# Attention scores: both key ranges of a head packed side by side, each query/key half contracted over its own 64 partitions into its own PSUM bank

A Trainium2 kernel in Tile, reviewed for correctness before it was run.

## The reference

~~~python
import math
import jax, jax.numpy as jnp
from jax import lax
import numpy as np
D_MODEL = 1024
BATCH = 1
SEQ = 256
DEPTH = 4
N_MIXERS = 3
N_A = (DEPTH + 2) // 3
N_B = (DEPTH + 1) // 3
N_C = DEPTH // 3
CONV_KERNEL = 31
DA_HEADS = 8
DA_HEAD_DIM = 64
Q_BLOCK = 128
GMLP_FFN = 6 * D_MODEL
GMLP_HALF = GMLP_FFN // 2
GMLP_GROUPS = 4
CHUNK = 128
FFN_DIM = ((8 * D_MODEL // 3 + 127) // 128) * 128
FFN_CONV = 3
ALPHA = (2 * DEPTH) ** 0.25
BETA = (8 * DEPTH) ** -0.25
LN_EPS = 1e-5
RMS_EPS = 1e-5
kernel_name = "hybrid_conv_diffattn_gmlp_deepnorm"
def layer_norm(x, g, b):
    xf = x.astype(jnp.float32)
    mu = jnp.mean(xf, axis=-1, keepdims=True)
    var = jnp.mean(jnp.square(xf - mu), axis=-1, keepdims=True)
    y = (xf - mu) * lax.rsqrt(var + LN_EPS) * g.astype(jnp.float32) + b.astype(jnp.float32)
    return y.astype(x.dtype)
def causal_dwconv(x, w, b):
    k_width, ch = w.shape
    y = lax.conv_general_dilated(
        x, w[:, None, :].astype(x.dtype), window_strides=(1,),
        padding=[(k_width - 1, 0)],
        dimension_numbers=("NWC", "WIO", "NWC"),
        feature_group_count=ch)
    return y + b
def conformer_conv(x, w_in, b_in, w_dw, b_dw, ln_g, ln_b, w_out, b_out):
    h = x @ w_in + b_in
    a, g = jnp.split(h, 2, axis=-1)
    h = a * jax.nn.sigmoid(g)
    h = causal_dwconv(h, w_dw, b_dw)
    h = jax.nn.silu(layer_norm(h, ln_g, ln_b))
    return h @ w_out + b_out
def diff_attention(x, w_qkv, lq1, lk1, lq2, lk2, subln_g, w_o, lambda_init):
    bsz, seq, _ = x.shape
    f32 = jnp.float32
    qkv = x @ w_qkv
    q, k, v = jnp.split(qkv, 3, axis=-1)
    q = q.reshape(bsz, seq, DA_HEADS, 2, DA_HEAD_DIM)
    k = k.reshape(bsz, seq, DA_HEADS, 2, DA_HEAD_DIM)
    v = v.reshape(bsz, seq, DA_HEADS, 2 * DA_HEAD_DIM)
    lam = (jnp.exp(jnp.sum(lq1.astype(f32) * lk1.astype(f32)))
           - jnp.exp(jnp.sum(lq2.astype(f32) * lk2.astype(f32))) + lambda_init)
    n_blk = seq // Q_BLOCK
    q_blocks = jnp.moveaxis(
        q.reshape(bsz, n_blk, Q_BLOCK, DA_HEADS, 2, DA_HEAD_DIM), 1, 0)
    k_pos = jnp.arange(seq)
    scale = DA_HEAD_DIM ** -0.5
    def attend(args):
        qb, blk = args
        s = jnp.einsum("bqhcd,bkhcd->bhcqk", qb, k,
                       preferred_element_type=f32) * scale
        q_pos = blk * Q_BLOCK + jnp.arange(Q_BLOCK)
        mask = k_pos[None, :] <= q_pos[:, None]
        p = jax.nn.softmax(jnp.where(mask, s, -jnp.inf), axis=-1)
        a = p[:, :, 0] - lam * p[:, :, 1]
        return jnp.einsum("bhqk,bkhe->bqhe", a.astype(v.dtype), v)
    o = lax.map(attend, (q_blocks, jnp.arange(n_blk)))
    o = jnp.moveaxis(o, 0, 1).reshape(bsz, seq, DA_HEADS, 2 * DA_HEAD_DIM)
    of = o.astype(f32)
    of = (of * lax.rsqrt(jnp.mean(of * of, axis=-1, keepdims=True) + RMS_EPS)
          * subln_g.astype(f32) * (1.0 - lambda_init))
    return of.astype(x.dtype).reshape(bsz, seq, DA_HEADS * 2 * DA_HEAD_DIM) @ w_o
def chunked_gmlp(x, w_in, b_in, ln_g, ln_b, w_s, b_s, w_out, b_out):
    bsz, seq, _ = x.shape
    z = jax.nn.gelu(x @ w_in + b_in, approximate=False)
    u, v = jnp.split(z, 2, axis=-1)
    v = layer_norm(v, ln_g, ln_b)
    v = v.reshape(bsz, seq // CHUNK, CHUNK, GMLP_GROUPS, GMLP_HALF // GMLP_GROUPS)
    tril = jnp.tril(jnp.ones((CHUNK, CHUNK), dtype=bool))
    w = jnp.where(tril[None], w_s, jnp.zeros_like(w_s))
    sv = jnp.einsum("gts,bnsgc->bntgc", w, v) + b_s.T[:, :, None]
    out = u * sv.reshape(bsz, seq, GMLP_HALF)
    return out @ w_out + b_out
def conv_ffn(x, w_up, b_up, w_dw, b_dw, w_down, b_down):
    h = x @ w_up + b_up
    h = causal_dwconv(h, w_dw, b_dw)
    g, val = jnp.split(h, 2, axis=-1)
    return (jax.nn.silu(g) * val) @ w_down + b_down
def _normal(k, shape, scale):
    return jax.random.normal(k, shape, jnp.float32) * scale
def setup_inputs(seed: int = 0) -> dict:
    key = jax.random.key(seed)
    ks = iter(jax.random.split(key, 48))
    D = D_MODEL
    F = FFN_DIM
    qkv_w = 3 * DA_HEADS * 2 * DA_HEAD_DIM
    attn_w = DA_HEADS * 2 * DA_HEAD_DIM
    return {
        "x": _normal(next(ks), (BATCH, SEQ, D), 1.0),
        "a_w_in": _normal(next(ks), (N_A, D, 2 * D), D ** -0.5),
        "a_b_in": _normal(next(ks), (N_A, 2 * D), 0.01),
        "a_w_dw": _normal(next(ks), (N_A, CONV_KERNEL, D), CONV_KERNEL ** -0.5),
        "a_b_dw": _normal(next(ks), (N_A, D), 0.01),
        "a_ln_g": 1.0 + _normal(next(ks), (N_A, D), 0.01),
        "a_ln_b": _normal(next(ks), (N_A, D), 0.01),
        "a_w_out": _normal(next(ks), (N_A, D, D), BETA * D ** -0.5),
        "a_b_out": _normal(next(ks), (N_A, D), 0.01),
        "b_w_qkv": _normal(next(ks), (N_B, D, qkv_w), D ** -0.5),
        "b_lq1": _normal(next(ks), (N_B, DA_HEAD_DIM), 0.1),
        "b_lk1": _normal(next(ks), (N_B, DA_HEAD_DIM), 0.1),
        "b_lq2": _normal(next(ks), (N_B, DA_HEAD_DIM), 0.1),
        "b_lk2": _normal(next(ks), (N_B, DA_HEAD_DIM), 0.1),
        "b_subln_g": 1.0 + _normal(next(ks), (N_B, 2 * DA_HEAD_DIM), 0.01),
        "b_w_o": _normal(next(ks), (N_B, attn_w, D), BETA * attn_w ** -0.5),
        "c_w_in": _normal(next(ks), (N_C, D, GMLP_FFN), D ** -0.5),
        "c_b_in": _normal(next(ks), (N_C, GMLP_FFN), 0.01),
        "c_ln_g": 1.0 + _normal(next(ks), (N_C, GMLP_HALF), 0.01),
        "c_ln_b": _normal(next(ks), (N_C, GMLP_HALF), 0.01),
        "c_w_s": _normal(next(ks), (N_C, GMLP_GROUPS, CHUNK, CHUNK), CHUNK ** -0.5),
        "c_b_s": 1.0 + _normal(next(ks), (N_C, GMLP_GROUPS, CHUNK), 0.01),
        "c_w_out": _normal(next(ks), (N_C, GMLP_HALF, D), BETA * GMLP_HALF ** -0.5),
        "c_b_out": _normal(next(ks), (N_C, D), 0.01),
        "f_w_up": _normal(next(ks), (DEPTH, D, 2 * F), D ** -0.5),
        "f_b_up": _normal(next(ks), (DEPTH, 2 * F), 0.01),
        "f_w_dw": _normal(next(ks), (DEPTH, FFN_CONV, 2 * F), FFN_CONV ** -0.5),
        "f_b_dw": _normal(next(ks), (DEPTH, 2 * F), 0.01),
        "f_w_down": _normal(next(ks), (DEPTH, F, D), BETA * F ** -0.5),
        "f_b_down": _normal(next(ks), (DEPTH, D), 0.01),
        "ln_mix_g": 1.0 + _normal(next(ks), (DEPTH, D), 0.01),
        "ln_mix_b": _normal(next(ks), (DEPTH, D), 0.01),
        "ln_ffn_g": 1.0 + _normal(next(ks), (DEPTH, D), 0.01),
        "ln_ffn_b": _normal(next(ks), (DEPTH, D), 0.01),
    }
def reference(x,
              a_w_in, a_b_in, a_w_dw, a_b_dw, a_ln_g, a_ln_b, a_w_out, a_b_out,
              b_w_qkv, b_lq1, b_lk1, b_lq2, b_lk2, b_subln_g, b_w_o,
              c_w_in, c_b_in, c_ln_g, c_ln_b, c_w_s, c_b_s, c_w_out, c_b_out,
              f_w_up, f_b_up, f_w_dw, f_b_dw, f_w_down, f_b_down,
              ln_mix_g, ln_mix_b, ln_ffn_g, ln_ffn_b):
    for i in range(DEPTH):
        kind = i % N_MIXERS
        j = i // N_MIXERS
        if kind == 0:
            y = conformer_conv(x, a_w_in[j], a_b_in[j], a_w_dw[j], a_b_dw[j],
                               a_ln_g[j], a_ln_b[j], a_w_out[j], a_b_out[j])
        elif kind == 1:
            lambda_init = 0.8 - 0.6 * math.exp(-0.3 * i)
            y = diff_attention(x, b_w_qkv[j], b_lq1[j], b_lk1[j], b_lq2[j], b_lk2[j],
                               b_subln_g[j], b_w_o[j], lambda_init)
        else:
            y = chunked_gmlp(x, c_w_in[j], c_b_in[j], c_ln_g[j], c_ln_b[j],
                             c_w_s[j], c_b_s[j], c_w_out[j], c_b_out[j])
        x = layer_norm(ALPHA * x + y, ln_mix_g[i], ln_mix_b[i])
        f = conv_ffn(x, f_w_up[i], f_b_up[i], f_w_dw[i], f_b_dw[i],
                     f_w_down[i], f_b_down[i])
        x = layer_norm(ALPHA * x + f, ln_ffn_g[i], ln_ffn_b[i])
    return x
_first_inputs = setup_inputs
def setup_inputs(seed=0):
    import zlib
    import numpy as np
    out = dict(_first_inputs(seed))
    spreads = {}
    factors = {'a_b_in': 8.0,
     'a_b_dw': 8.0,
     'a_ln_g': 8.0,
     'a_ln_b': 8.0,
     'a_b_out': 6.321,
     'b_lq1': 8.0,
     'b_lq2': 4.482,
     'b_subln_g': 8.0,
     'c_b_in': 8.0,
     'c_ln_g': 8.0,
     'c_ln_b': 8.0,
     'c_b_s': 8.0,
     'c_b_out': 8.0,
     'f_b_up': 8.0,
     'f_b_dw': 8.0,
     'f_b_down': 4.432,
     'ln_mix_b': 2.726,
     'ln_ffn_b': 2.673}
    for name, (base, spread) in spreads.items():
        noise = np.random.default_rng([zlib.crc32(name.encode()), seed]).standard_normal(out[name].shape)
        drawn = base * np.exp(spread * noise) if base else spread * noise
        out[name] = __import__('jax').numpy.asarray(drawn.astype(out[name].dtype))
    for name, factor in factors.items():
        out[name] = (out[name] * factor).astype(out[name].dtype)
    return out
_narrow_inputs = setup_inputs
def setup_inputs(seed=0):
    out = dict(_narrow_inputs(seed))
    wider = {'a_ln_g': 4.06,
     'a_ln_b': 3.99,
     'b_lq1': 4.46,
     'b_subln_g': 6.51,
     'c_ln_g': 12.0,
     'c_ln_b': 12.0,
     'c_b_s': 9.79}
    for name, times in wider.items():
        mean = out[name].mean()
        out[name] = (mean + times * (out[name] - mean)).astype(out[name].dtype)
    return out
_drawn_inputs = setup_inputs
def setup_inputs(seed=0):
    import zlib
    import numpy as np
    out = dict(_drawn_inputs(seed))
    spreads = {}
    factors = {'b_lq1': 8.0, 'b_lq2': 8.0, 'b_lk2': 8.0}
    for name, (base, spread) in spreads.items():
        noise = np.random.default_rng([zlib.crc32(name.encode()), seed]).standard_normal(out[name].shape)
        drawn = base * np.exp(spread * noise) if base else spread * noise
        out[name] = __import__('jax').numpy.asarray(drawn.astype(out[name].dtype))
    for name, factor in factors.items():
        out[name] = (out[name] * factor).astype(out[name].dtype)
    return out
~~~

## The kernel before

This version passed the check below.

Parts that the change does not touch are left out, as marked.

~~~python
import math
from contextlib import ExitStack
import concourse.bass as bass
import concourse.tile as tile
from concourse import mybir
from concourse.masks import make_identity
from concourse._compat import with_exitstack
F32 = mybir.dt.float32
F32R = mybir.dt.float32r
BF16 = mybir.dt.bfloat16
AF = mybir.ActivationFunctionType
ALU = mybir.AluOpType
AX = mybir.AxisListType
P = 128
D = 1024
T = 256
KT = D // P
DEPTH = 4
F = 2816
NPAIR = F // 256
KW = 31
PAD = KW - 1
HEADS = 8
HALF = 3072
ALPHA = (2 * DEPTH) ** 0.25
EPS = 1e-5
GROUPS = ((6, 6, 7, 7), (6, 6, 6, 7))
COPIES = (("VAAVAAVAAVAAVAAA", "AAAAAAAAAAAAAAAA", "VAAAVAAAVAAAVAAA", "VAGVAVAVGVAVAVGA"),
          ("VVAVAVAVVAVAVAVA", "VAAAAAAAAAAAAAAA", "VAAAAVAAAAVAAAAA", "VAGVAVAVGVAVAVGA"))
GMIN, GMAX = min(map(min, GROUPS)), max(map(max, GROUPS))
@with_exitstack
def trunk(ctx: ExitStack, tc: tile.TileContext, ins, out):
    nc = tc.nc
    pe, dve, act, pool = nc.tensor, nc.vector, nc.scalar, nc.gpsimd
    const = ctx.enter_context(tc.tile_pool(name="const", bufs=1))
    wpool = ctx.enter_context(tc.tile_pool(name="wpool", bufs=4))
    vecs = ctx.enter_context(tc.tile_pool(name="vecs", bufs=1))
    small = ctx.enter_context(tc.tile_pool(name="small", bufs=8))
    accp = ctx.enter_context(tc.tile_pool(name="accp", bufs=1, space=bass.MemoryType.PSUM))
    mmp = ctx.enter_context(tc.tile_pool(name="mmp", bufs=4, space=bass.MemoryType.PSUM))
    ident = const.tile([P, P], F32, name="ident")
    make_identity(nc, ident)
    ident4 = const.tile([P, 32], F32, name="ident4")
    for q in range(4):
        pool.tensor_copy(ident4[32 * q:32 * q + 32, :], ident[32 * q:32 * q + 32, 32 * q:32 * q + 32])
    neghalf = const.tile([P, 1], F32, name="neghalf")
    pool.memset(neghalf, -0.5)
    def bank():
        return mmp.tile([P, 512], F32, name="mm", tag="mm")
    def acc_bank(t, h):
        return accp.tile([P, 512], F32, name=f"acc{t}{h}", tag=f"acc{t}{h}")
# ... lines 52 to 54 left out
    def load(src, a, b, parts=1):
        raw = wpool.tile([P, a, b], F32, name="raw", tag="raw")
# ... lines 57 to 60 left out
    def halves(raw, a, b, parts=1, low_after=None):
        hi = wpool.tile([P, 2048 // b, b], F32R, name="whi", tag="whi")[:, 0:a, :]
        lo = wpool.tile([P, 2048 // b, b], F32R, name="wlo", tag="wlo")[:, 0:a, :]
# ... lines 64 to 75 left out
    def cols(w, c0, n=256, k0=0, kn=KT):
        return w[k0 * P:(k0 + kn) * P, c0:c0 + n].rearrange("(k p) n -> p k n", p=P)
    def unit_cols(w, c0, n=256, k0=0, kn=KT, parts=1):
        return halves(load(cols(w, c0, n, k0, kn), kn, n), kn, n, parts)
    def unit_rows(w, k0, parts=1):
        return halves(load(w[k0 * P:(k0 + 2) * P, :].rearrange("(k p) n -> p k n", p=P), 2, D), 2, D, parts)
    def split(dst_h, dst_l, raw):
# ... lines 83 to 88 left out
    def bcast(vec, n, name, pool_=None, bufs=None):
        t = (pool_ or vecs).tile([P, n], F32, name=name, tag=name, bufs=bufs)
        nc.sync.dma_start(out=t, in_=vec.rearrange("(o n) -> o n", o=1).broadcast_to([P, n]))
        return t
    def row_tile():
        return vecs.tile([P, P], F32, name="prow", tag="prow", bufs=6)
    def load_rows(srcs):
# ... lines 96 to 100 left out
        return tiles
    def to_cols(dst, tiles, ps=None):
        n0 = 0
        ps = ps or bank()
# ... lines 105 to 108 left out
    def rstd_of(var, eps, scale=1.0):
        ve = small.tile([P, 1], F32, name="ve")
        dve.tensor_scalar(out=ve, in0=var, scalar1=scale, scalar2=eps, op0=ALU.mult, op1=ALU.add)
        rs = small.tile([P, 1], F32, name="rs")
        pool.tensor_tensor(out=rs, in0=ve, in1=neghalf, op=ALU.pow)
        return rs
    def moments(st):
        mv = small.tile([P, 2], F32, name="mv")
        dve.bn_aggr(out=mv, in_=st)
        return mv, rstd_of(mv[:, 1:2], EPS)
    xa = [const.tile([P, D], F32, name=f"xa{t}") for t in range(2)]
    xT = const.tile([P, 2, KT, P], F32, name="xT")
    xT_s = const.tile([P, 2, 2, KT, P], F32R, name="xT_s")
    xT_h, xT_l = xT_s[:, 0], xT_s[:, 1]
    xT_hl = xT_s.rearrange("p s t k n -> p (s t) k n")
    def to_channels(t, lv, between=None):
        for q in range(2):
            ps = bank() if t == 0 else acc_bank(0, q)
# ... lines 127 to 147 left out
    def layer_norm(t, acc, lv):
        x = xa[t]
        st = small.tile([P, 2, 6], F32, name="bnst")
# ... lines 151 to 179 left out
    def proj_cols_wide(ps, ws, n):
        wh, wl = ws
        for k in range(KT):
            pe.matmul(out=ps, lhsT=wh[:, k, n * P:(n + 1) * P], rhs=xT_hl[:, :, k, :], start=k == 0, stop=False)
            pe.matmul(out=ps[:, :T], lhsT=wl[:, k, n * P:(n + 1) * P], rhs=xT_h[:, :, k, :], start=False, stop=k == KT - 1)
    def proj_cols_f32(ps, w, n, t, halfway=None):
        for k in range(KT):
            if k == KT // 2 and halfway:
                halfway()
            pe.matmul(out=ps[:, t * P:(t + 1) * P], lhsT=w[:, k, n * P:(n + 1) * P], rhs=xT[:, t, k, :], start=k == 0, stop=k == KT - 1)
    def proj_cols_f32_pair(pss, w, t):
        for k in range(KT):
            for n in range(2):
                pe.matmul(out=pss[n][:, t * P:(t + 1) * P], lhsT=w[:, k, n * P:(n + 1) * P], rhs=xT[:, t, k, :], start=k == 0, stop=k == KT - 1)
    def proj_tokens(ps, ws, t):
        for k in range(KT):
            wh, wl = ws[k // 4]
            mm3(ps, xT_h[:, t, k, :], xT_l[:, t, k, :], wh[:, k % 4, :], wl[:, k % 4, :], k == 0, k == KT - 1)
    def proj_tokens_f32(ps, ws, t):
        for k in range(KT):
            pe.matmul(out=ps, lhsT=xT[:, t, k, :], rhs=ws[k // 4][:, k % 4, :], start=k == 0, stop=k == KT - 1)
    def proj_rows(acc, t, hh, hl, ws, kl, k0, nk, halves_=(0, 1)):
        wh, wl = ws
        for k in range(2):
            for h in halves_:
                hs = slice(h * 512, (h + 1) * 512)
                mm3(acc[t][h], hh[:, t, kl + k, :], hl[:, t, kl + k, :], wh[:, k, hs], wl[:, k, hs], k0 + k == 0, k0 + k == nk - 1)
    def ffn_params(i):
        bu = ins["f_b_up"][i].rearrange("(r c) -> r c", c=P)
# ... lines 209 to 211 left out
        def turned():
            prm = vecs.tile([P, 264], F32, name="prm", tag="prm", bufs=2)
            to_cols(prm, rows)
            cb = prm[:, 220:264]
            dve.tensor_tensor(out=cb, in0=prm[:, 176:220], in1=prm[:, 0:44], op=ALU.mult)
            dve.tensor_tensor(out=cb, in0=cb, in1=prm[:, 44:88], op=ALU.add)
            return [prm[:, 44 * k:44 * (k + 1)] for k in range(6)]
        return turned
    def ffn(i, prm, lv, turn, nxt):
        with tc.tile_pool(name=f"ffn{i}", bufs=2) as p:
# ... lines 222 to 224 left out
            def taps(ps, c, yy, wide=True):
                hp = p.tile([P, T + 2], F32, name="hp", tag="hp", bufs=4)
                pool.memset(hp[:, 0:2], 0.0)
                if wide:
                    act.activation(out=hp[:, 2:], in_=ps[:, T:], func=AF.Identity, bias=b_up[:, c:c + 1])
                    dve.tensor_tensor(out=hp[:, 2:], in0=ps[:, :T], in1=hp[:, 2:], op=ALU.add)
                    act.activation(out=yy, in_=hp[:, 2:].rearrange("p (t n) -> p t n", t=2), func=AF.Identity, scale=w2[:, c:c + 1], bias=b_dw[:, c:c + 1])
                else:
                    act.activation(out=hp[:, 2:], in_=ps[:, :T], func=AF.Identity, bias=b_up[:, c:c + 1])
                    act.activation(out=yy, in_=ps[:, :T].rearrange("p (t n) -> p t n", t=2), func=AF.Identity, scale=w2[:, c:c + 1], bias=cb[:, c:c + 1])
                for d, w_ in ((1, w1), (0, w0)):
                    dve.scalar_tensor_tensor(out=yy, in0=hp[:, d:d + T].rearrange("p (t n) -> p t n", t=2), scalar=w_[:, c:c + 1], in1=yy, op0=ALU.mult, op1=ALU.add)
            def up(pr):
                y = [p.tile([P, 2, 2, P], F32, name=f"y{s}", tag=f"y{s}") for s in range(2)]
                if pr == 0:
                    raws = [load(cols(wu, s * F), KT, 256) for s in range(2)]
                    bks = [[bank() for n in range(2)] for s in range(2)]
                    for t in range(2):
                        for s, n in ((0, 0), (0, 1), (1, 0)):
                            proj_cols_f32(bks[s][n], raws[s], n, t, turn if (t, s, n) == (0, 1, 0) else None)
                    proj_cols(bks[1][1], halves(raws[1][:, :, P:], KT, P), 0)
                    for s in range(2):
                        for n in range(2):
                            taps(bks[s][n], s * 22 + n, y[s][:, :, n, :], False)
                else:
                    for s in range(2):
                        ws = unit_cols(wu, s * F + pr * 256)
                        for n in range(2):
                            ps = bank()
                            proj_cols_wide(ps, ws, n)
                            taps(ps, s * 22 + pr * 2 + n, y[s][:, :, n, :])
                act.activation(out=y[0], in_=y[0], func=AF.Silu)
                dve.tensor_tensor(out=y[0], in0=y[0], in1=y[1], op=ALU.mult)
                hh = p.tile([P, 2, 2, P], F32R, name="hh", tag="hh", bufs=5)
                hl = p.tile([P, 2, 2, P], F32R, name="hl", tag="hl", bufs=5)
# ... lines 260 to 280 left out
    def conv_params(j):
# ... lines 282 to 296 left out
        def turned(ps=None):
            prm = vecs.tile([P, 40 + (KW - 4 * GMIN) * 8 + 32 * GMAX], F32, name="cprm", tag="cprm")
            to_cols(prm, rows, ps)
            return prm
        return turned
    def conv_weights(j, pr, parts=1):
        return [load(cols(ins["a_w_in"][j], s * D + pr * 256), KT, 256, parts) for s in (1, 0)]
    def conv(j, prm, lv, turn, nxt, w_first):
        with tc.tile_pool(name=f"conv{j}", bufs=2) as p:
            wout = ins["a_w_out"][j]
            z = [xT[:, t].rearrange("p k n -> p (k n)") for t in range(2)]
            hh, hl = xT_h, xT_l
            def split_weights(raws, parts=1):
                return [halves(w, KT, 256, parts) for w in raws]
            def project(pr, ws=None):
                ws = ws or conv_weights(j, pr)
                bks = [bank() for n in range(2)]
# ... lines 314 to 326 left out
                for t in range(2):
                    for n, s in ((0, 0), (1, 0), (0, 1)) if t == 0 else ((0, 0), (0, 1), (1, 0)):
                        proj_cols_f32(bks[n][:, s * T:(s + 1) * T], ws[s], n, t, turn if (t, n, s) == (0, 0, 1) else None)
                proj_cols(bks[1][:, T:], halves(ws[1][:, :, P:], KT, P), 0)
                return bks
# ... lines 332 to 337 left out
            def diagonals(pr):
                shape = [P, 8, GROUPS[j][pr], 32]
                dg = p.tile([P, 8, GMAX, 32], F32, name="dg", tag="dg")[:, :, 0:GROUPS[j][pr], :]
                with tc.issue_after(order["dve"]):
                    dve.tensor_tensor(out=dg, in0=ident4.unsqueeze(1).unsqueeze(1).broadcast_to(shape),
                                      in1=w_pe[:, 8 * pr:8 * pr + 8, 0:GROUPS[j][pr]].unsqueeze(3).broadcast_to(shape), op=ALU.mult)
                return dg
            def tap(pr, k, n):
                c = 8 * (k - 4 * GMIN) + 2 * pr + n
                return hp[pr][:, n, k:k + T], w_rest[:, c:c + 1], cv[pr][:, n, :]
            def glu(pr, bks):
                hp[pr] = p.tile([P, 2, PAD + T], F32, name="chp", tag="chp", bufs=3)
                pool.memset(hp[pr][:, :, 0:PAD], 0.0)
                cv[pr] = p.tile([P, 2, T], F32, name="cv", tag="cv", bufs=3)
                h4[pr] = p.tile([P, 2, 4, PAD + T], F32, name="h4", tag="h4")
                pool.memset(h4[pr][:, :, :, 0:PAD], 0.0)
                last = {}
                def copies(a, b):
                    for r in range(4):
                        for s in range(4):
                            src, dst = hp[pr][32 * r:32 * r + 32, a:b, PAD:], h4[pr][32 * s:32 * s + 32, a:b, r, PAD - s:PAD - s + T]
                            who = COPIES[j][pr][4 * r + s]
                            if who == "A":
                                last["act"] = act.activation(out=dst, in_=src, func=AF.Identity).ins
                            elif who == "V":
                                last["dve"] = dve.tensor_copy(dst, src).ins
                            else:
                                pool.tensor_copy(dst, src)
                for n in range(2):
                    c = 2 * pr + n
                    sg = p.tile([P, T], F32, name="sg", tag="sg")
                    act.activation(out=sg, in_=bks[n][:, :T], func=AF.Sigmoid, bias=b_in[:, 8 + c:9 + c])
                    dve.scalar_tensor_tensor(out=hp[pr][:, n, PAD:], in0=bks[n][:, T:], scalar=b_in[:, c:c + 1], in1=sg, op0=ALU.add, op1=ALU.mult)
                    x, w, y = tap(pr, 4 * GROUPS[j][pr], n)
                    last["tap"] = act.activation(out=y, in_=x, func=AF.Identity, scale=w, bias=b_dw[:, c:c + 1]).ins
                    if pr == 3:
                        copies(n, n + 1)
# ... lines 375 to 377 left out
            def rest(pr):
                for k in range(4 * GROUPS[j][pr] + 1, KW):
                    for n in range(2):
                        x, w, y = tap(pr, k, n)
                        dve.scalar_tensor_tensor(out=y, in0=x, scalar=w, in1=y, op0=ALU.mult, op1=ALU.add)
            def taps(pr, t0=0, t1=T, ns=(0, 1)):
                if (pr, t0) not in sums:
                    sums[pr, t0] = bank().rearrange("p (n t) -> p n t", n=2)
                ps = sums[pr, t0][:, :, 0:t1 - t0]
                for n in ns:
                    for g in reversed(range(GROUPS[j][pr])):
                        first_g = g == GROUPS[j][pr] - 1
                        a = t0 if first_g else max(t0, PAD - 4 * g - 3)
                        for r in range(4):
                            pe.matmul(out=ps[32 * r:32 * r + 32, n, a - t0:], lhsT=dg[pr][:, 4 * n + r, g, :], rhs=h4[pr][:, n, r, 4 * g + a:4 * g + t1],
                                      start=first_g, stop=g == 0)
                y = cv[pr][:, ns[0]:ns[-1] + 1, t0:t1]
                return dve.tensor_tensor(out=y, in0=ps[:, ns[0]:ns[-1] + 1, :], in1=y, op=ALU.add).ins
            def to_tokens(pr, t):
                for n in range(2):
                    c = 2 * pr + n
                    pe.transpose(out=tm[t][c // 4][:, (c % 4) * P:(c % 4 + 1) * P], in_=cv[pr][:, n, t * P:(t + 1) * P], identity=ident)
            st = [small.tile([P, 2, 6], F32, name="bnst") for t in range(2)]
            def stats(t, h):
                with tc.issue_after(order["dve"]):
                    return dve.bn_stats(out=st[t][:, h, :], in_=tm[t][h]).ins
            def normalise(t, h, mv, rs):
                return dve.tensor_scalar(out=z[t][:, h * 512:(h + 1) * 512], in0=tm[t][h], scalar1=mv[:, 0:1], scalar2=rs, op0=ALU.subtract, op1=ALU.mult).ins
            def turn_z(t, q):
                ps = bank()
                for n in range(4):
                    pe.transpose(out=ps[:, n * P:(n + 1) * P], in_=z[t][:, (4 * q + n) * P:(4 * q + n + 1) * P], identity=ident)
                return ps
            def activate(t, q, ps):
                sw = p.tile([P, 4, P], F32, name="sw", tag="sw")
                for n in range(4):
                    c = 4 * q + n
                    act.activation(out=sw[:, n, :], in_=ps[:, n * P:(n + 1) * P], func=AF.Silu, scale=lg[:, c:c + 1], bias=lb[:, c:c + 1])
                sl = (slice(None), t, slice(4 * q, 4 * q + 4))
                order["dve"] = split(hh[sl], hl[sl], sw).ins
            hp, h4 = [None] * 4, [None] * 4
            dg, cv, sums = [None] * 4, [None] * 4, {}
            ws = split_weights(w_first[1], 4) if j == 0 else split_weights(conv_weights(j, 1))
            dg[0] = diagonals(0)
            order["act"] = glu(0, b0)["tap"]
            rest(0)
            b = project(1, ws)
# ... lines 425 to 429 left out
            ws += split_weights(raws[1:])
            order["act"] = last["act"]
            rest(1)
            taps(0)
# ... lines 434 to 450 left out
            last = glu(3, b)
            order["act"], order["dve"] = last["act"], last["dve"]
            rest(3)
            taps(2, 0, P)
# ... lines 455 to 467 left out
            taps(3, P, T, (0,))
            pss = [turn_z(0, q) for q in range(2)]
            taps(3, P, T, (1,))
            to_tokens(2, 1)
            for q in range(2):
                activate(0, q, pss[q])
                ws.append(unit_rows(wout, 4) if q else halves(raws[1], 2, D))
            acc = [[bank(), bank()], None]
            proj_rows(acc, 0, hh, hl, ws[0], 0, 0, KT)
            to_tokens(3, 1)
            stats(1, 1)
            mv, rs = moments(st[1])
            for h in range(2):
                order["dve"] = normalise(1, h, mv, rs)
            ws.append(unit_rows(wout, 6))
            if j == 0:
                first["residual"]()
            for q in (1, 2):
                proj_rows(acc, 0, hh, hl, ws[q], 2 * q, 2 * q, KT)
            pss = [turn_z(1, q) for q in range(2)]
            for q in range(2):
                activate(1, q, pss[q])
            acc[1] = [acc_bank(1, h) for h in range(2)]
            def step(t, q, h):
                q = q if t else q + 3
                proj_rows(acc, t, hh, hl, ws[q], 2 * q, 2 * q, KT, h)
            return finish(acc, lv, step, (1, 4)), nxt
    def attention_params(li, j):
        rows = load_rows([ins["b_subln_g"][j:j + 1, :]])
        lam_init = 0.8 - 0.6 * math.exp(-0.3 * li)
        def turned():
            sub = vecs.tile([P, 8], F32, name="sub")
            to_cols(sub, rows)
            dve.tensor_scalar(out=sub[:, 1:2], in0=sub[:, 0:1], scalar1=1.0 - lam_init, scalar2=None, op0=ALU.mult)
            return sub
        return turned
    def attention(li, j, sub, lv, turn, nxt):
        lam_init = 0.8 - 0.6 * math.exp(-0.3 * li)
        with tc.tile_pool(name=f"attn{j}", bufs=2) as p:
            w = ins["b_w_qkv"][j]
            v = p.tile([P, 2, D], F32, name="v", tag="v", bufs=1)
            raws = [load(cols(w, 2 * D, 512, 4 * kk, 4), 4, 512) for kk in range(2)]
            for t in range(2):
                ps = bank()
                proj_tokens_f32(ps, raws, t)
                if t == 0:
                    turn()
                act.activation(out=v[:, t, 0:512], in_=ps, func=AF.Identity)
            mask = p.tile([P, 2 * P], F32, name="mask", tag="mask", bufs=1)
            pool.memset(mask, 0.0)
            pool.affine_select(out=mask[:, P:], in_=mask[:, P:], pattern=[[-1, P]], compare_op=ALU.is_ge, fill=-1e30, base=0, channel_multiplier=1)
            ws = [unit_cols(w, 2 * D + 512, 512, 4 * kk, 4) for kk in range(2)]
            for t in range(2):
                ps = bank()
                proj_tokens(ps, ws, t)
                act.activation(out=v[:, t, 512:], in_=ps, func=AF.Identity)
            es = []
            with tc.issue_after(order["act"]), tc.issue_after(order["dve"]):
                for n in ("1", "2"):
                    lq = bcast(ins["b_lq" + n][j], 64, "lq" + n, p, 1)
                    lk = bcast(ins["b_lk" + n][j], 64, "lk" + n, p, 1)
                    dve.tensor_tensor(out=lq, in0=lq, in1=lk, op=ALU.mult)
                    e = p.tile([P, 1], F32, name="le" + n, tag="le" + n, bufs=1)
                    dve.reduce_sum(out=e, in_=lq, axis=AX.X)
                    act.activation(out=e, in_=e, func=AF.Exp)
                    es.append(e)
                nlam = p.tile([P, 1], F32, name="nlam", tag="nlam", bufs=1)
                dve.tensor_tensor(out=nlam, in0=es[0], in1=es[1], op=ALU.subtract)
                dve.tensor_scalar(out=nlam, in0=nlam, scalar1=lam_init, scalar2=-1.0, op0=ALU.add, op1=ALU.mult)
            qz = [p.tile([P, 2, T], F32, name=f"qz{n}", tag=f"qz{n}", bufs=1) for n in range(4)]
            for q in qz:
                pool.memset(q, 0.0)
            oh = p.tile([P, 2, HEADS, P], F32R, name="oh", tag="oh", bufs=1)
            ol = p.tile([P, 2, HEADS, P], F32R, name="ol", tag="ol", bufs=1)
            def projections(hp_):
                wq = unit_cols(w, hp_ * 256, parts=4)
                wk = unit_cols(w, D + hp_ * 256, parts=4)
                res = [[None, None], [None, None]]
                def q_step(n):
                    ps = bank()
                    proj_cols(ps, wq, n)
                    q_ = res[n][0] = qz[(2 * hp_ + n) % 4]
                    for c in range(2):
                        act.activation(out=q_[c * 64:(c + 1) * 64, c, :], in_=ps[c * 64:(c + 1) * 64, :T], func=AF.Identity)
                def k_step(n):
                    ps = bank()
                    proj_cols(ps, wk, n)
                    k_ = res[n][1] = p.tile([P, T], F32, name="kT", tag="kT", bufs=4)
                    act.activation(out=k_, in_=ps[:, :T], func=AF.Identity)
                return res, [lambda: q_step(0), lambda: k_step(0), lambda: q_step(1), lambda: k_step(1)]
            def weights(qT, kT, t, ps):
                nk = (t + 1) * P
                psv = ps.rearrange("p (c n) -> p c n", c=2)[:, :, 0:nk]
                for c in range(2):
                    pe.matmul(out=psv[:, c, :], lhsT=qT[:, c, t * P:(t + 1) * P], rhs=kT[:, 0:nk], start=True, stop=True)
                s = p.tile([P, 2, T], F32, name="s", tag="s", bufs=4)
                sv = s[:, :, 0:nk]
                mk = mask[:, 2 * P - nk:].unsqueeze(1).broadcast_to([P, 2, nk])
                dve.tensor_tensor(out=sv, in0=psv, in1=mk, op=ALU.add)
                mx = small.tile([P, 2], F32, name="mx")
                dve.reduce_max(out=mx, in_=sv, axis=AX.X)
                dve.tensor_scalar(out=mx, in0=mx, scalar1=-0.125, scalar2=None, op0=ALU.mult)
                sm = small.tile([P, 2], F32, name="sm")
                for c in range(2):
                    act.activation(out=s[:, c, 0:nk], in_=s[:, c, 0:nk], func=AF.Exp, scale=0.125, bias=mx[:, c:c + 1], accum_out=sm[:, c:c + 1])
                rc = small.tile([P, 2], F32, name="rc")
                dve.reciprocal(out=rc, in_=sm)
                dve.tensor_tensor(out=rc[:, 1:2], in0=rc[:, 1:2], in1=nlam, op=ALU.mult)
                dve.tensor_scalar(out=s[:, 0, 0:nk], in0=s[:, 0, 0:nk], scalar1=rc[:, 0:1], scalar2=None, op0=ALU.mult)
                dve.scalar_tensor_tensor(out=s[:, 0, 0:nk], in0=s[:, 1, 0:nk], scalar=rc[:, 1:2], in1=s[:, 0, 0:nk], op0=ALU.mult, op1=ALU.add)
                return s
            copied = []
            def turn_weights(sw):
                pa = bank()
                n = 0
                for t in range(2):
                    for kb in range(t + 1):
                        pe.transpose(out=pa[:, n * P:(n + 1) * P], in_=sw[t][:, 0, kb * P:(kb + 1) * P], identity=ident)
                        n += 1
                aT = p.tile([P, 3 * P], F32, name="aT", tag="aT")
                copied.append(dve.tensor_copy(aT, pa[:, 0:3 * P]).ins)
                return aT
            def values(h, aT, on):
                po = bank()
                n = 0
                for t in range(2):
                    for kb in range(t + 1):
                        pe.matmul(out=po[:, t * P:(t + 1) * P], lhsT=aT[:, n * P:(n + 1) * P], rhs=v[:, kb, h * P:(h + 1) * P], start=kb == 0, stop=kb == t)
                        n += 1
                ss = small.tile([P, 2], F32, name="ss")
                for t in range(2):
                    sq = p.tile([P, P], F32, name="sq", tag="sq")
                    last = act.activation(out=sq, in_=po[:, t * P:(t + 1) * P], func=AF.Square, accum_out=ss[:, t:t + 1]).ins
                ve = small.tile([P, 2], F32, name="mx")
                dve.tensor_scalar(out=ve, in0=ss, scalar1=1.0 / P, scalar2=EPS, op0=ALU.mult, op1=ALU.add)
                rs = small.tile([P, 2], F32, name="sm")
                pool.tensor_tensor(out=rs, in0=ve, in1=neghalf.broadcast_to([P, 2]), op=ALU.pow)
                def scaled():
                    for t in range(2):
                        act.activation(out=on[:, t, :], in_=po[:, t * P:(t + 1) * P], func=AF.Identity, scale=rs[:, t:t + 1])
                return scaled, last
            def turn_head(h, on, ps):
                for t in range(2):
                    pe.transpose(out=ps[:, t * P:(t + 1) * P], in_=on[:, t, :], identity=ident)
                pst = ps[:, :T].rearrange("p (t n) -> p t n", t=2)
                act.activation(out=oh[:, :, h, :], in_=pst, func=AF.Identity, scale=sub[:, 1:2])
                dve.scalar_tensor_tensor(out=ol[:, :, h, :], in0=pst, scalar=sub[:, 1:2], in1=oh[:, :, h, :].bitcast(F32), op0=ALU.mult, op1=ALU.subtract)
            def run(pair, pieces, before, score_bank, spare_bank):
                hp_, qk = pair
                sw = [[weights(qk[n][0], qk[n][1], t, score_bank(n, t)) for t in range(2)] for n in range(2)]
                on = [p.tile([P, 2, P], F32, name="on", tag="on", bufs=4) for n in range(2)]
                pieces[0]()
                before(spare_bank)
                pieces[1]()
                aT0 = turn_weights(sw[0])
                pieces[2]()
                aT1 = turn_weights(sw[1])
                scaled = [values(2 * hp_, aT0, on[0])]
                if hp_ < 3:
                    scaled.pop()[0]()
                pieces[3]()
                scaled.append(values(2 * hp_ + 1, aT1, on[1]))
                with tc.issue_after(scaled[-1][1]):
                    for f, _ in scaled:
                        f()
                def end(spare_bank):
                    for n in range(2):
                        turn_head(2 * hp_ + n, on[n], spare_bank(n))
                return end
            qk, st = projections(0)
            for s in st:
                s()
            prm = nxt()
            lv = lv()
            end = lambda spare_bank: None
            for hp_ in range(3):
                nqk, st = projections(hp_ + 1)
                end = run((hp_, qk), st, end, acc_bank, lambda n: acc_bank(n, 0))
                qk = nqk
            prm = prm()
            wo = [unit_rows(ins["b_w_o"][j], 2 * q, parts=4) for q in range(3)]
            acc = [[acc_bank(0, h) for h in range(2)], None]
            def step(t, q, h=(0, 1)):
                proj_rows(acc, t, oh, ol, wo[q], 2 * q, 2 * q, KT, h)
            end = run((3, qk), [lambda: step(0, 0), lambda: step(0, 1), lambda: step(0, 2), lambda: None], end, lambda n, t: bank() if n else acc_bank(1, t), lambda n: acc_bank(1, n))
            wo.append(halves(load(ins["b_w_o"][j][6 * P:].rearrange("(k p) n -> p k n", p=P), 2, D), 2, D, 4, copied[-1]))
            acc[1] = [acc_bank(1, h) for h in range(2)]
            step(1, 0)
            end(lambda n: bank())
            return finish(acc, lv, lambda t, q, h: step(t, 3 if t == 0 else q + 1, h), (1, 3)), prm
    def gmlp_params(j):
        rows_b = load_rows([ins["c_b_in"][j][0:HALF].rearrange("(r c) -> r c", c=P)])
        rows_w = load_rows([ins["c_w_s"][j, gi] for gi in range(4)])
        bs = vecs.tile([P, 4, P], F32, name="bs")
        nc.sync.dma_start(out=bs, in_=ins["c_b_s"][j].rearrange("(o g) t -> o g t", o=1).broadcast_to([P, 4, P]))
        def turned():
            bu = vecs.tile([P, 24], F32, name="gbu")
            to_cols(bu, rows_b)
            wsT = vecs.tile([P, 4, P], F32, name="wsT")
            to_cols(wsT.rearrange("p g t -> p (g t)"), rows_w)
            for gi in range(4):
                pool.affine_select(out=wsT[:, gi, :], in_=wsT[:, gi, :], pattern=[[1, P]], compare_op=ALU.is_ge, fill=0.0, base=0, channel_multiplier=-1)
            return bu, wsT, bs
        return turned
    def gmlp(j, prm, lv, turn, nxt):
        bu, wsT, bs = prm
        with tc.tile_pool(name=f"gmlp{j}", bufs=2) as p:
            w = ins["c_w_in"][j]
            v = [p.tile([P, HALF], F32, name=f"gv{t}", tag=f"gv{t}", bufs=1) for t in range(2)]
            st = [p.tile([P, 6, 6], F32, name=f"gst{t}", tag=f"gst{t}", bufs=1) for t in range(2)]
            def v_chunk(c):
                cs = slice(c * 512, (c + 1) * 512)
                src = [cols(w, HALF + c * 512, 512, 4 * kk, 4) for kk in range(2)]
                ws = [load(s, 4, 512) if c == 0 else halves(load(s, 4, 512), 4, 512) for s in src]
                bv = bcast(ins["c_b_in"][j][HALF + c * 512:HALF + (c + 1) * 512], 512, "gvec", p, 3)
                for t in range(2):
# ... lines 684 to 688 left out
                    else:
                        proj_tokens(vp, ws, t)
                    dve.tensor_tensor(out=v[t][:, cs], in0=vp, in1=bv, op=ALU.add)
                    act.activation(out=v[t][:, cs], in_=v[t][:, cs], func=AF.Gelu)
                    dve.bn_stats(out=st[t][:, c, :], in_=v[t][:, cs])
            v_chunk(0)
            for c in range(1, 6):
# ... lines 696 to 698 left out
            def project(pr):
                ws = unit_cols(w, pr * 256)
                u = us[pr] = p.tile([P, 2, 2, P], F32, name="u", tag="u", bufs=3)
                for n in range(2):
# ... lines 703 to 705 left out
                    un = u[:, :, n, :]
                    act.activation(out=un, in_=ps[:, T:].rearrange("p (t n) -> p t n", t=2), func=AF.Identity, bias=bu[:, c:c + 1])
                    dve.tensor_tensor(out=un, in0=ps[:, :T].rearrange("p (t n) -> p t n", t=2), in1=un, op=ALU.add)
                    act.activation(out=un, in_=un, func=AF.Gelu)
            project(0)
            mvs = []
            for t in range(2):
                mvs.append(moments(st[t]))
            def normalise(c):
                cs = slice(c * 512, (c + 1) * 512)
                gv = bcast(ins["c_ln_g"][j][cs], 512, "gvec", p, 3)
                bv = bcast(ins["c_ln_b"][j][cs], 512, "gvec", p, 3)
                for t in range(2):
                    mv, rs = mvs[t]
                    dve.scalar_tensor_tensor(out=v[t][:, cs], in0=v[t][:, cs], scalar=mv[:, 0:1], in1=gv, op0=ALU.subtract, op1=ALU.mult)
                    dve.scalar_tensor_tensor(out=v[t][:, cs], in0=v[t][:, cs], scalar=rs, in1=bv, op0=ALU.mult, op1=ALU.add)
            acc = accs()
            def gate(pr):
                u = us.pop(pr)
                hh = p.tile([P, 2, 2, P], F32R, name="ghh", tag="ghh", bufs=4)
                hl = p.tile([P, 2, 2, P], F32R, name="ghl", tag="ghl", bufs=4)
                sv = bank()
                for n in range(2):
                    c = 2 * pr + n
                    for t in range(2):
                        pe.matmul(out=sv[:, (2 * t + n) * P:(2 * t + n + 1) * P], lhsT=v[t][:, c * P:(c + 1) * P], rhs=wsT[:, c // 6, :], start=True, stop=True)
                gi = pr // 3
                sb = p.tile([P, 4, P], F32, name="sb", tag="sb", bufs=1)
                dve.tensor_tensor(out=sb, in0=sv.rearrange("p (m t) -> p m t", t=P), in1=bs[:, gi:gi + 1, :].broadcast_to([P, 4, P]), op=ALU.add)
                dve.tensor_tensor(out=u, in0=sb.rearrange("p (t n) q -> p t n q", t=2), in1=u, op=ALU.mult)
                split(hh, hl, u)
                pend.append((pr, hh, hl))
# ... lines 738 to 756 left out
            return finish(acc, lv, lambda t, q, h: down(*its[q], t, h), (len(its), len(its))), nxt
    mix_bias = [ins["a_b_out"][0], None, ins["c_b_out"][0], ins["a_b_out"][1]]
    def ln_vectors(kind, i, nbias, halves_, last=False):
        return {"g": bcast(ins[f"ln_{kind}_g"][i], D, "lng"), "b": bcast(ins[f"ln_{kind}_b"][i], D, "lnb"),
                "nb": None if nbias is None else bcast(nbias, D, "nb"), "halves": halves_, "last": last}
    def load_x(t):
        for h in range(2):
            nc.sync.dma_start(out=xa[t][:, h * 512:(h + 1) * 512], in_=ins["x"][0, t * P:(t + 1) * P, h * 512:(h + 1) * 512])
    def warm(n):
        ps = acc_bank(1, 0)
        for _ in range(n):
            pe.matmul(out=ps[:, 0:P], lhsT=ident, rhs=ident, start=True, stop=True)
    def first_weights(s, pr):
        return load(cols(ins["a_w_in"][0], s * D + pr * 256), KT, 256, 4)
    load_x(0)
    first = {"halves": True}
    gate = first_weights(1, 0)
    load_x(1)
# ... lines 775 to 781 left out
    for i in range(DEPTH):
        def lv():
            if i:
                return ln_vectors("mix", i, ins["f_b_down"][i], True)
            vectors = ln_vectors("mix", 0, mix_bias[0], True)
            def residuals():
                with tc.issue_after(order["dve"]):
# ... lines 789 to 794 left out
        if i % 3 == 0:
            turn, prm = conv(i // 3, prm, lv, turn, nxt, w_first if i == 0 else None)
        elif i % 3 == 1:
            turn, prm = attention(i, i // 3, prm, lv, turn, nxt)
        else:
            turn, prm = gmlp(i // 3, prm, lv, turn, nxt)
        last = i == DEPTH - 1
        lv = lambda: ln_vectors("ffn", i, None if last else mix_bias[i + 1], True, last)
        nxt = [lambda: conv_params((i + 1) // 3), lambda: attention_params(i + 1, (i + 1) // 3), lambda: gmlp_params((i + 1) // 3)][(i + 1) % 3]
        turn, prm = ffn(i, prm, lv, turn, None if last else nxt)
_INS = ["x", "a_w_in", "a_b_in", "a_w_dw", "a_b_dw", "a_ln_g", "a_ln_b", "a_w_out", "a_b_out",
        "b_w_qkv", "b_lq1", "b_lk1", "b_lq2", "b_lk2", "b_subln_g", "b_w_o",
# ... lines 807 to 809 left out
def kernel(**inputs):
# ... lines 811 to 815 left out
    for name in _INS:
        a = _np.ascontiguousarray(inputs[name])
        arrays[f"in_{name}_dram"] = a
        aps[name] = nc.dram_tensor(f"in_{name}_dram", a.shape, mybir.dt.from_np(a.dtype), kind="ExternalInput").ap()
    out = nc.dram_tensor("out_0_dram", (1, T, D), F32, kind="ExternalOutput").ap()
# ... lines 821 to 826 left out
~~~

## The change

The change drops the zero-padded query tiles `qz` and their clears, and keeps each head's query as one plain `[P, T]` tile like the key. Each of the two score maps is a matmul over 64 partitions, at partition 0 or 64, so the two halves occupy different row tiles of the array and write different banks. The scores of both query blocks sit next to each other (128 columns, then 256), so one mask add per half covers a whole head. The weights then stay in one `[P, 2, 3 * P]` tile from which three transposes feed the value matmuls.

~~~diff
--- before.py
+++ after.py
@@ -512,11 +512,12 @@
                 proj_tokens_f32(ps, raws, t)
                 if t == 0:
                     turn()
                 act.activation(out=v[:, t, 0:512], in_=ps, func=AF.Identity)
-            mask = p.tile([P, 2 * P], F32, name="mask", tag="mask", bufs=1)
+            mask = p.tile([P, 3 * P], F32, name="mask", tag="mask", bufs=1)
             pool.memset(mask, 0.0)
-            pool.affine_select(out=mask[:, P:], in_=mask[:, P:], pattern=[[-1, P]], compare_op=ALU.is_ge, fill=-1e30, base=0, channel_multiplier=1)
+            for n in (0, 2):
+                pool.affine_select(out=mask[:, n * P:(n + 1) * P], in_=mask[:, n * P:(n + 1) * P], pattern=[[-1, P]], compare_op=ALU.is_ge, fill=-1e30, base=0, channel_multiplier=1)
             ws = [unit_cols(w, 2 * D + 512, 512, 4 * kk, 4) for kk in range(2)]
             for t in range(2):
                 ps = bank()
                 proj_tokens(ps, ws, t)
@@ -533,11 +534,8 @@
                     es.append(e)
                 nlam = p.tile([P, 1], F32, name="nlam", tag="nlam", bufs=1)
                 dve.tensor_tensor(out=nlam, in0=es[0], in1=es[1], op=ALU.subtract)
                 dve.tensor_scalar(out=nlam, in0=nlam, scalar1=lam_init, scalar2=-1.0, op0=ALU.add, op1=ALU.mult)
-            qz = [p.tile([P, 2, T], F32, name=f"qz{n}", tag=f"qz{n}", bufs=1) for n in range(4)]
-            for q in qz:
-                pool.memset(q, 0.0)
             oh = p.tile([P, 2, HEADS, P], F32R, name="oh", tag="oh", bufs=1)
             ol = p.tile([P, 2, HEADS, P], F32R, name="ol", tag="ol", bufs=1)
             def projections(hp_):
                 wq = unit_cols(w, hp_ * 256, parts=4)
@@ -545,46 +543,45 @@
                 res = [[None, None], [None, None]]
                 def q_step(n):
                     ps = bank()
                     proj_cols(ps, wq, n)
-                    q_ = res[n][0] = qz[(2 * hp_ + n) % 4]
-                    for c in range(2):
-                        act.activation(out=q_[c * 64:(c + 1) * 64, c, :], in_=ps[c * 64:(c + 1) * 64, :T], func=AF.Identity)
+                    q_ = res[n][0] = p.tile([P, T], F32, name="qT", tag="qT", bufs=4)
+                    act.activation(out=q_, in_=ps[:, :T], func=AF.Identity)
                 def k_step(n):
                     ps = bank()
                     proj_cols(ps, wk, n)
                     k_ = res[n][1] = p.tile([P, T], F32, name="kT", tag="kT", bufs=4)
                     act.activation(out=k_, in_=ps[:, :T], func=AF.Identity)
                 return res, [lambda: q_step(0), lambda: k_step(0), lambda: q_step(1), lambda: k_step(1)]
-            def weights(qT, kT, t, ps):
-                nk = (t + 1) * P
-                psv = ps.rearrange("p (c n) -> p c n", c=2)[:, :, 0:nk]
+            def weights(qT, kT, pss):
+                parts = [(t, slice(t * P, (2 * t + 1) * P)) for t in range(2)]
+                for t, ks in parts:
+                    for c in range(2):
+                        cs = slice(c * 64, (c + 1) * 64)
+                        pe.matmul(out=pss[c][:, ks.start:ks.start + (t + 1) * P], lhsT=qT[cs, t * P:(t + 1) * P], rhs=kT[cs, 0:(t + 1) * P], start=True, stop=True)
+                s = p.tile([P, 2, 3 * P], F32, name="s", tag="s", bufs=3)
                 for c in range(2):
-                    pe.matmul(out=psv[:, c, :], lhsT=qT[:, c, t * P:(t + 1) * P], rhs=kT[:, 0:nk], start=True, stop=True)
-                s = p.tile([P, 2, T], F32, name="s", tag="s", bufs=4)
-                sv = s[:, :, 0:nk]
-                mk = mask[:, 2 * P - nk:].unsqueeze(1).broadcast_to([P, 2, nk])
-                dve.tensor_tensor(out=sv, in0=psv, in1=mk, op=ALU.add)
-                mx = small.tile([P, 2], F32, name="mx")
-                dve.reduce_max(out=mx, in_=sv, axis=AX.X)
-                dve.tensor_scalar(out=mx, in0=mx, scalar1=-0.125, scalar2=None, op0=ALU.mult)
-                sm = small.tile([P, 2], F32, name="sm")
-                for c in range(2):
-                    act.activation(out=s[:, c, 0:nk], in_=s[:, c, 0:nk], func=AF.Exp, scale=0.125, bias=mx[:, c:c + 1], accum_out=sm[:, c:c + 1])
-                rc = small.tile([P, 2], F32, name="rc")
-                dve.reciprocal(out=rc, in_=sm)
-                dve.tensor_tensor(out=rc[:, 1:2], in0=rc[:, 1:2], in1=nlam, op=ALU.mult)
-                dve.tensor_scalar(out=s[:, 0, 0:nk], in0=s[:, 0, 0:nk], scalar1=rc[:, 0:1], scalar2=None, op0=ALU.mult)
-                dve.scalar_tensor_tensor(out=s[:, 0, 0:nk], in0=s[:, 1, 0:nk], scalar=rc[:, 1:2], in1=s[:, 0, 0:nk], op0=ALU.mult, op1=ALU.add)
+                    dve.tensor_tensor(out=s[:, c, :], in0=pss[c][:, 0:3 * P], in1=mask, op=ALU.add)
+                for t, ks in parts:
+                    ks = slice(ks.start, ks.start + (t + 1) * P)
+                    sv = s[:, :, ks]
+                    mx = small.tile([P, 2], F32, name="mx")
+                    dve.reduce_max(out=mx, in_=sv, axis=AX.X)
+                    dve.tensor_scalar(out=mx, in0=mx, scalar1=-0.125, scalar2=None, op0=ALU.mult)
+                    sm = small.tile([P, 2], F32, name="sm")
+                    for c in range(2):
+                        act.activation(out=sv[:, c, :], in_=sv[:, c, :], func=AF.Exp, scale=0.125, bias=mx[:, c:c + 1], accum_out=sm[:, c:c + 1])
+                    rc = small.tile([P, 2], F32, name="rc")
+                    dve.reciprocal(out=rc, in_=sm)
+                    dve.tensor_tensor(out=rc[:, 1:2], in0=rc[:, 1:2], in1=nlam, op=ALU.mult)
+                    dve.tensor_scalar(out=sv[:, 0, :], in0=sv[:, 0, :], scalar1=rc[:, 0:1], scalar2=None, op0=ALU.mult)
+                    dve.scalar_tensor_tensor(out=sv[:, 0, :], in0=sv[:, 1, :], scalar=rc[:, 1:2], in1=sv[:, 0, :], op0=ALU.mult, op1=ALU.add)
                 return s
             copied = []
             def turn_weights(sw):
                 pa = bank()
-                n = 0
-                for t in range(2):
-                    for kb in range(t + 1):
-                        pe.transpose(out=pa[:, n * P:(n + 1) * P], in_=sw[t][:, 0, kb * P:(kb + 1) * P], identity=ident)
-                        n += 1
+                for n in range(3):
+                    pe.transpose(out=pa[:, n * P:(n + 1) * P], in_=sw[:, 0, n * P:(n + 1) * P], identity=ident)
                 aT = p.tile([P, 3 * P], F32, name="aT", tag="aT")
                 copied.append(dve.tensor_copy(aT, pa[:, 0:3 * P]).ins)
                 return aT
             def values(h, aT, on):
@@ -613,9 +610,9 @@
                 act.activation(out=oh[:, :, h, :], in_=pst, func=AF.Identity, scale=sub[:, 1:2])
                 dve.scalar_tensor_tensor(out=ol[:, :, h, :], in0=pst, scalar=sub[:, 1:2], in1=oh[:, :, h, :].bitcast(F32), op0=ALU.mult, op1=ALU.subtract)
             def run(pair, pieces, before, score_bank, spare_bank):
                 hp_, qk = pair
-                sw = [[weights(qk[n][0], qk[n][1], t, score_bank(n, t)) for t in range(2)] for n in range(2)]
+                sw = [weights(qk[n][0], qk[n][1], [score_bank(n, c) for c in range(2)]) for n in range(2)]
                 on = [p.tile([P, 2, P], F32, name="on", tag="on", bufs=4) for n in range(2)]
                 pieces[0]()
                 before(spare_bank)
                 pieces[1]()
~~~

## The check

The check is the build for the chip, then a run in the instruction-level simulator with its race detector on. The run must end, and the outputs must be finite and agree with the reference within bounds. The ways it can end:

A. it passes
B. a data race: two accesses to the same memory (SBUF, PSUM or DRAM) that nothing orders, a PSUM bank conflict among them
C. a semaphore race: a wait that different increments can meet, or an increment or clear that is not ordered with a wait and can change what the wait sees
D. deadlock or hang: instructions wait on each other for ever, whether the build finds the cycle, the simulator stops, or the run times out
E. NaN or inf turns up in an output or on the way
F. wrong values: finite, but they differ from the reference by more than the check allows
G. a read of memory that was never written or still holds another tile's data, or an access out of bounds
H. the build refuses the kernel: no space, an operand or instruction that the hardware rules do not allow, or a check of the builder such as low-precision accumulation
I. the chip stops the program with an error

## The review, before the run

**Row-tiled matmuls and PSUM banks.** This is the riskiest area.
- The operands `qT[cs, ...]` and `kT[cs, ...]` both start at partition 0 or both at 64, with K = 64. Both starts are legal row positions, and the output starts at partition 0 with M = 128.
- The Trainium skill's PSUM page says that different row tiles must not write one bank at the same time. Here c = 0 always writes `pss[0]` and c = 1 always writes `pss[1]`.
- In issue order the four matmuls go to bank 0, bank 1, bank 0, bank 1. The two writes of one bank come from the same row tile.
- For pairs 0 to 2 the banks are acc00/acc01 (n = 0) and acc10/acc11 (n = 1). For pair 3 they are acc10/acc11 and then two `bank()` tiles. Among the score matmuls, no two row tiles ever share a bank.
- Inside `attention`, the other users of the acc banks are full-height matmuls and transposes.
- All operands are F32, not F32R. `taps` in the convolution already uses F32 column tiles.

**Start flags.** In each bank, t = 0 writes columns 0:128 and t = 1 writes 128:384, both with `start=True, stop=True`. The second start clears bits, not data, and nothing accumulates afterwards. The old code did the same with its two c halves in one bank. The width is 384 × 4 = 1536 bytes, under 2 KiB.

**Uninitialised reads.** The DVE add reads `pss[c][:, 0:3 * P]`, and the two matmuls cover exactly 0:384. `mask` is cleared whole before both selects. `s` is fully written by the two adds. `qT` is written on all 128 partitions.

**Indices.**
- `parts` gives (0, 0:128) and (1, 128:384), and the later recomputation of `ks` gives the same ranges.
- Mask block 0 is the diagonal for t = 0, block 1 is zero for t = 1 against keys 0:128, and block 2 is the diagonal for t = 1. This matches the old `mask[:, 2 * P - nk:]`.
- The transposes n = 0, 1, 2 read (t0,kb0), (t1,kb0), (t1,kb1), which is the order that `values` still walks.
- Query and key channels lie as c * 64 + d on the partitions, so `cs` selects the right half.

**Slots.**
- `s` has 3 buffers and two tiles per run. The second tile of the next run needs the slot of `sw[0]`, whose last reader is `turn_weights(sw[0])` in the preceding run. No cycle arises.
- `qT` has 4 buffers and two per pair, the same rotation as `kT`. Pair h+2 reuses the slots of pair h after its scores are done.
- In pair 3, `mm` takes two score tiles, then pa0, pa1, po0 and po1. The score tiles free after the mask adds, pa0 after its copy. Only po0 and po1 stay held until `scaled`, so at most two of four slots are long-lived.
- acc10/acc11 go from scores to `before(spare_bank)` and then to `acc[1]`, in code order as before. `acc[0]` is first written in `pieces[0]`, after the scores.
- `small` tags `mx`, `sm` and `rc` keep the same count and order.

**SBUF.** Per partition: mask +512, `qz` −8192, `qT` +4096, `s` +1024 (9216 against 8192). The net is −2560 bytes.

**Ordering.** Each mask add depends on both writes of its bank, and Tile emits the wait. Exp, scaling and combination work in place on disjoint column ranges of `s`, and the transposes follow them. `copied` still holds the last copy for `low_after`.

**Numerics.** The old padding added only zero products, so the scores are the same sums. Maximum, exponent, `accum_out` and combination use the same formulas over the same columns. Masked entries still get −1e30, and every row keeps its diagonal entry.

**Stale names.** All of `attention` is shown and no use of `qz` remains. The `score_bank` lambda still takes two arguments, the second now being c.

**Least trusted place.** `lhsT=qT[cs, ...]` at partition 64, because the attention code used only full-height contractions here before. The operand starts agree and the position is a legal one.

Chances: A 88, B 3, C 0, D 3, E 0, F 1, G 1, H 4, I 0.

Forecast: A.

## The result

The version passed the check. It also gave the right result on a Trainium2 chip.

## Which parts matter

Each of these was run through the same check:

- the change without its part at lines 516 to 518 (from `mask = p.tile([P, 2 * P], F32, name="mask", tag="mask", bufs=1)`) of the kernel before: was refused by the build ("AssertionError: tensor_tensor free size mismatch: AP[0] has 384 elements per partition, AP[2] has 256 elements per partition /   line 794, in trunk: turn, prm = attention(i, i // 3, prm, lv, turn, nxt) /   line 641, in attention: end = run((hp_, qk), st, end, acc_bank, lambda n: acc_bank(n, 0))")
- the change without its part at lines 537 to 539 (from `qz = [p.tile([P, 2, T], F32, name=f"qz{n}", tag=f"qz{n}", bufs=1) for `) of the kernel before: was refused by the build ("ValueError: Not enough space for pool "attn0" with 59.59375 kb per partition, max_allocated=0 in MemoryType.SB. There was 54.5 kb per partition left /   Pool allocated at kernel.py:506 /   line 823, in kernel: trunk(tc, aps, out)")

## Why

The rewrite keeps the old mathematics and moves it to a layout in which every byte that is read has been written. The run passed the check and gave the right result on the chip.

**Two row tiles, two banks.** `lhsT=qT[cs, t * P:(t + 1) * P], rhs=kT[cs, 0:(t + 1) * P]` starts both operands at partition 0 or both at partition 64. The halves therefore sit in different row tiles. The Trainium skill's "PSUM — Partial Sum Buffer" page says two row tiles may not write one bank at the same time and leaves that to software.

The code meets this by indexing banks by half: `out=pss[c][...]`, with `[score_bank(n, c) for c in range(2)]`. Had the banks stayed indexed by query block, as in the old `score_bank(n, t)`, both halves would have shared one bank (not run).

**Coverage of the bank.** The mask add reads `pss[c][:, 0:3 * P]`. The matmuls write 0:128 for t = 0 and 128:384 for t = 1, which is 1536 of the bank's 2048 bytes. Each region has one matmul with `start=True, stop=True`. The second start clears only bits, and nothing accumulates onto the first region afterwards.

**The mask.** The three blocks are diagonal, zero, diagonal, from `for n in (0, 2)` after a full `memset`. They line up with the packed scores (t0,kb0), (t1,kb0), (t1,kb1). The mask and the packing must move together: with the old two-block mask the build refused the add, 384 elements against 256. A mask of the right width with the wrong block selected would have built and produced wrong attention weights (not run).

**Order of the transposes.** `for n in range(3)` reads the blocks in the order in which `values` walks `t` and `kb`. `values` needed no change.

**Plain query tile.** The old full-height contraction needed zeros in the other half. The new one touches only the 64 partitions of its half, and the single activation writes all 128 partitions of `qT`. The dropped products were all zero, so the scores are the same sums.

**SBUF space.** With `qz` left in, the build refused pool `attn0`: 59.59375 kb per partition with 54.5 kb left. `qz` is 4 × 2 × 256 × 4 bytes, or 8 kb. The passing version therefore needs 51.59375 kb, with 2.90625 kb to spare. A fourth buffer for `s` would cost 3 kb and by this arithmetic would not fit (not run). Removing `qz` is thus required by space as well as made possible by the half-height matmuls.

**Slots.** A run allocates two `s` tiles from three slots. The second tile of the next run reuses the slot of the current run's first tile. The last reader of that tile, `turn_weights(sw[0])`, stands earlier in code order. `qT` rotates as `kT` does: four slots, two per pair, with a pair's scores finished before the pair two later writes its queries.

**What is not settled.** No run varied the bank choice, the number of `s` or `qT` buffers, or, at the right width, the mask blocks. The two ablations show only that the wider mask and the removal of `qz` are needed to build. Neither shows whether the change saves time.

## On a chip

A simulator pass alone would leave open whether the two row tiles really stay clear of a bank collision under the chip's own timing, which the Trainium skill's "PSUM — Partial Sum Buffer" page says the hardware does not arbitrate. Here the same version also gave the right result on a Trainium2 chip, so the point is closed for that run, and the bank-per-half indexing in the code is the reason to expect it again.

## The review in hindsight

The review was right, and the deciding step was working out the banks: "c = 0 always writes `pss[0]` and c = 1 always writes `pss[1]`", followed through all pairs including the last one with its `bank()` tiles. Matching the three mask blocks against the old mask slices, and the three transposes against the order in `values`, covered the main ways the new layout could give wrong values.

The space check was right as well. It gave a correct net change, "The net is −2560 bytes", and a net saving over a version that built is enough to conclude that this one fits. It listed `qz` at −8192 but did not spell out that the fit hangs on that removal; the refused build shows that keeping the tiles overruns the pool by about 5 kb. Its own figures, +4096, +1024 and +512 bytes without the −8192, already showed growth of 5632 bytes.

## What to carry to other kernels

When a full-height matmul with zero padding becomes two matmuls over 64 partitions, check that the two row tiles write different PSUM banks, and index the banks by the half and not by some other loop variable. When several score blocks are packed into one tile, list the blocks in order and check that the matmul outputs, the mask and every later reader use the same list. Add up the SBUF cost with each removed tile put back, because a removal that looks like cleanup may be what makes the pool fit.
